# A change to a kernel

A Trainium2 kernel in raw Bass. Each change is traced through the code before it is run; then its result is given, and at the end why.

## The inputs

From the reference program:

~~~python
D_MODEL = 1024
BATCH = 1
SEQ = 256
DEPTH = 2
HEAD_DIM = 64
LRU_WIDTH = D_MODEL // 2
LRU_BLOCKS = LRU_WIDTH // HEAD_DIM
SB_HEADS = D_MODEL // 256
FOX_HEADS = D_MODEL // 256
SB_WIDTH = SB_HEADS * HEAD_DIM
FOX_WIDTH = FOX_HEADS * HEAD_DIM
D_MIX = LRU_WIDTH + SB_WIDTH + FOX_WIDTH
CONV_WIDTH = 4
LRU_C = 8.0
D_FF = 2816
Q_BLOCK = 128
N_SUB = 3
EPS = 1e-6
SPLIT_SIZES = (LRU_WIDTH, LRU_WIDTH,
               SB_WIDTH, SB_WIDTH, SB_WIDTH,
               FOX_WIDTH, FOX_WIDTH, FOX_WIDTH,
               FOX_HEADS)
N_IN = sum(SPLIT_SIZES)
SPLIT_POINTS = tuple(int(v) for v in np.cumsum(SPLIT_SIZES)[:-1])
CHUNK = 64
NEG_INF = -1e30
N_MIXERS = 4
GROUP_W = D_MODEL // N_MIXERS
D_MIX_2 = N_MIXERS * GROUP_W
POOL_WINDOWS = (2, 4, 8, 16)
N_POOL_GROUPS = len(POOL_WINDOWS)
POOL_GROUP = GROUP_W // N_POOL_GROUPS
CA_HEADS = GROUP_W // HEAD_DIM
CA_LEFT_CHUNKS = 8
CA_MAX_REL = 256
CA_REL_SIZE = CHUNK + CA_MAX_REL
SA_HEADS = GROUP_W // HEAD_DIM
def setup_inputs(seed=0):
    out = dict(first_inputs(seed))
    for name, value in second_inputs(seed + 1).items():
        if name != "x":
            out[name + "_2"] = value
    return out
def setup_inputs(seed=0):
    import zlib
    import numpy as np
    out = dict(_drawn_inputs(seed))
    spreads = {}
    factors = {'b_rgate': 8.0,
     'b_igate': 8.0,
     'g_mix_2': 3.311,
     'pool_scale_2': 4.66,
     'ca_rel_2': 2.877,
     'mla_g_cq_2': 8.0,
     'mla_g_ckv_2': 7.61,
     'g_group_2': 4.321,
     'g_ffn_2': 4.576}
    for name, (base, spread) in spreads.items():
        noise = np.random.default_rng([zlib.crc32(name.encode()), seed]).standard_normal(out[name].shape)
        drawn = base * np.exp(spread * noise) if base else spread * noise
        out[name] = jnp.asarray(drawn.astype(out[name].dtype))
    for name, factor in factors.items():
        out[name] = (out[name] * factor).astype(out[name].dtype)
    return out
~~~

## The kernel

This version passes the check below. Parts that the changes do not touch are left out, as marked.

~~~python
from contextlib import ExitStack
import numpy as np
import concourse.bass as bass
from concourse import mybir
F32 = mybir.dt.float32
F32R = mybir.dt.float32r
ALU = mybir.AluOpType
ACT = mybir.ActivationFunctionType
AX = mybir.AxisListType
D = 1024
S = 256
KD = 8
# ... lines 13 to 34 left out
VEC_SPEC = [("c", 8), ("c2", 8), ("gfinal", 8), ("t5", 4), ("lam", 8)]
# ... lines 36 to 41 left out
SUBS = [("ffn", 0, 0), ("mix1", 0, 1), ("ffn", 0, 2), ("ffn", 1, 0), ("mix1", 1, 1), ("ffn", 1, 2),
        ("mix2", 0, 0), ("ffn", 0, 1), ("mix2", 1, 0), ("ffn", 1, 1)]
NSUB = len(SUBS)
# ... lines 45 to 48 left out
FFN_AT = {n: j for j, n in enumerate(n for n in range(NSUB) if SUBS[n][0] == "ffn")}
# ... lines 50 to 53 left out
ROUNDS = {"mix1": ((0, 1, 2, 3), (6, 7, 4, 5)), "mix2": ((6, 7, 0, 1, 4, 5), (2, 3))}
OTILES = {"mix1": ((6, 0), (6, 1), (4, 0), (4, 1)), "mix2": ((6, 0), (0, 0), (6, 1), (0, 1), (4, 0), (4, 1), (2, 0), (2, 1))}
OUT0 = {1: 0, 4: 4, 6: 8, 8: 16}
ADA_AT = {"mix1": (3, 5, 8), "mix2": (1, 2, 3)}
def ada_halves(n, t):
    first = FIRST_ADA + sum(ADA_N[:n])
    halves = range(2 * ADA_N[n])
    if SUBS[n][0] == "ffn":
        at = [q for q in halves if 3 + q * (NTICK["ffn"] - 3) // len(halves) == t]
    else:
        at = [q for q in halves if ADA_AT[SUBS[n][0]][q // 2] == t]
    return [(first + q // 2, q % 2) for q in at]
def build(nc, A):
    ctx = ExitStack()
    with ctx:
        def sb(name, shape, dtype=F32):
            return ctx.enter_context(nc.sbuf_tensor(name, shape, dtype))
        def sem(name):
            return ctx.enter_context(nc.semaphore(name))
        PS = ctx.enter_context(nc.psum_tensor("PS", [128, 8, 512], F32))
        ring = sb("ring", [128, NSLOT, SLOT])
        X = sb("X", [128, KD, S])
        HH = sb("HH", [128, KD, S + 2], F32R)
        HL = sb("HL", [128, KD, S + 2], F32R)
        WH = sb("WH", [128, NSPLIT, HALF], F32R)
        WL = sb("WL", [128, NSPLIT, HALF], F32R)
        WFH = sb("WFH", [128, 2, 32], F32R)
        WFL = sb("WFL", [128, 2, 32], F32R)
        SQ = sb("SQ", [128, KD, S])
        CN = sb("CN", [128, NCONST])
        VC = sb("VC", [128, NVEC])
        MOD = sb("MOD", [128, 240])
        AB = sb("AB", [128, 96])
        SM_ = sb("SMALL", [128, 188])
        R = sb("R", [128, S])
        CB = sb("CB", [128, 2, D])
        SCR_N = 22248
        scr_at = nc.sbuf_base
        SCR = sb("SCR", [128, SCR_N])
        AH = nc.alloc_sbuf_tensor_at("AH", [128, NF, S], F32R, offset=scr_at)
        AL = nc.alloc_sbuf_tensor_at("AL", [128, NF, S], F32R, offset=scr_at + 4 * NF * S)
        s_slot = [sem(f"s_slot{i}") for i in range(NSLOT)]
        s_const, s_const_rest, s_vec, s_xload = sem("s_const"), sem("s_const_rest"), sem("s_vec"), sem("s_xload")
        s_gates, s_mlaw, s_poolw = sem("s_gates"), sem("s_mlaw"), sem("s_poolw")
        s_t5, s_toe_sa, s_toe_ca, s_out = sem("s_t5"), sem("s_toe_sa"), sem("s_toe_ca"), sem("s_out")
        s_hi, s_lo, s_half = sem("s_hi"), sem("s_lo"), sem("s_half")
        s_c, s_cmm, s_cb, s_mod = sem("s_c"), sem("s_cmm"), sem("s_cb"), sem("s_mod")
        s_astep, s_dstep = sem("s_astep"), sem("s_dstep")
        s_xt, s_x0, s_sq, s_ss, s_r = sem("s_xt"), sem("s_x0"), sem("s_sq"), sem("s_ss"), sem("s_r")
# ... lines 103 to 109 stand in the diff
        s_prep, s_wfh, s_zero1, s_zero2 = sem("s_prep"), sem("s_wfh"), sem("s_zero1"), sem("s_zero2")
        s_proj = sem("s_proj")
        s_asc, s_amx, s_aex = sem("s_asc"), sem("s_amx"), sem("s_aex")
        s_atr, s_apt, s_apv = sem("s_atr"), sem("s_apt"), sem("s_apv")
        s_gnsq, s_gnss, s_gnr = sem("s_gnsq"), sem("s_gnss"), sem("s_gnr")
        s_gny, s_gnh, s_gnl = sem("s_gny"), sem("s_gnh"), sem("s_gnl")
        s_u, s_gate, s_gelusq, s_gelup, s_sig, s_lrut, s_lrue = (sem("s_" + k) for k in (
            "u", "gate", "gelusq", "gelup", "sig", "lrut", "lrue"))
        s_om, s_mult, s_ylru = sem("s_om"), sem("s_mult"), sem("s_ylru")
        s_wf, s_fabs, s_fln, s_F = sem("s_wf"), sem("s_fabs"), sem("s_fln"), sem("s_F")
        s_fxsq, s_fxss, s_fxr, s_fox = sem("s_fxsq"), sem("s_fxss"), sem("s_fxr"), sem("s_fox")
        s_z, s_zl, s_zs, s_cum, s_ze, s_spv, s_fsel = (sem("s_" + k) for k in ("z", "zl", "zs", "cum", "ze", "spv", "fsel"))
        s_tk, s_relu, s_wsum, s_sel = sem("s_tk"), sem("s_relu"), sem("s_wsum"), sem("s_sel")
        s_savt, s_sav, s_krp, s_gcq, s_msq, s_mss, s_mr, s_rq, s_mn, s_rope, s_qkr = (sem("s_" + k) for k in (
            "savt", "sav", "krp", "gcq", "msq", "mss", "mr", "rq", "mn", "rope", "qkr"))
        s_mq, s_mk, s_mv, s_mkv, s_mlamask, s_zcak = (sem("s_" + k) for k in ("mq", "mk", "mv", "mkv", "mlamask", "zcak"))
        s_t5mm, s_t5c, s_pmix, s_poolmm = (sem("s_" + k) for k in ("t5mm", "t5c", "pmix", "poolmm"))
        s_o, s_oss, s_od, s_ot, s_oh, s_ol = (sem("s_" + k) for k in ("o", "oss", "od", "ot", "oh", "ol"))
        s_op2, s_xp = sem("s_op2"), sem("s_xp")
        def const(name, n=None, rows=128):
            n = n or dict(CONST_SPEC)[name]
            return CN[0:rows, CONST[name]:CONST[name] + n]
        def vec(name, i=0, n=1):
            return VC[:, VEC[name] + i:VEC[name] + i + n]
        ident, ones, bd, ntri, partner, rev, causal, nones = (const(n) for n in (
            "ident", "ones", "bd", "ntri", "partner", "rev", "causal", "nones"))
        eps = const("eps")
        one = const("one")
        chunk_of = (const("chunk")[:, 128:256], const("chunk")[:, 0:256])
        def v3(ap, a):
            return ap.rearrange("p (a s) -> p a s", a=a)
        def pair(b):
            return v3(PS[:, b, :], 2)
        units, UNIT0 = [], []
        for n, (kind, l, j) in enumerate(SUBS):
            UNIT0.append(len(units))
            if kind == "mix1":
                units += [(A[f"win{l}"][i], HALF) for i in range(8)] + [(A[f"winv{l}"][i], HALF) for i in range(2)]
                units += [(A[f"wout{l}"][i], HALF) for i in range(4)]
            elif kind == "mix2":
                units += [(A[f"win2_{l}"][i], HALF) for i in range(4)] + [(A[f"win2kv_{l}"], HALF // 2)]
                units += [(A[f"win2_{l}"][i], HALF) for i in (4, 5, 6)] + [(A[f"win2v_{l}"], HALF), (A[f"win2_{l}"][7], HALF)]
                units += [(A[f"wout2_{l}"][i], HALF) for i in range(4)]
            else:
                up, down = (f"up{l}{j // 2}", f"down{l}{j // 2}") if n < 6 else (f"ffn13_{l}", f"ffn2_{l}")
                units += [(A[up][i], HALF) for i in range(NF)] + [(A[down][i], HALF) for i in range(11)]
        UNIT0.append(len(units))
        loads = [("ada", i) for i in range(FIRST_ADA)] + [("unit", 0)]
        for n in range(NSUB):
# ... lines 159 to 181 left out
        G6 = SCR[:, 2 * NF * S:2 * NF * S + 1536].rearrange("p (i s) -> p i s", i=6)
# ... lines 183 to 194 left out
        Scratch.at = max(Scratch.at, 2 * NF * S + 1536)
# ... lines 196 to 202 left out
        FT = SQ[:, 0:2, :]
# ... lines 204 to 209 left out
        YH = nc.alloc_sbuf_tensor_at("YH", [128, KD, S], F32R, offset=scr_at)
        YL = nc.alloc_sbuf_tensor_at("YL", [128, KD, S], F32R, offset=scr_at + 4 * KD * S)
        P2_SM = [scr(1024) for _ in range(2)]
        PT2 = v3(scr(1024), 2)
        RL = [P2_SM[1], SQ[:, :, :].rearrange("p a s -> p (a s)")]
# ... lines 215 to 231 left out
        Scratch.at = max(Scratch.at, 2 * NF * S + 1536)
# ... lines 233 to 240 left out
        CAK = SQ[:, 0:4, :]
        OT = [SQ[:, 4 + i, :] for i in range(4)]
# ... lines 243 to 286 left out
        def turn_bank(n, o):
            return 6 + o % 2 if SUBS[n][0] == "mix1" else 7
        def up_bank(f):
            return 2 + 2 * f if f < 2 else (7, 0, 1, 2, 3)[(f - 2) % 5]
        def gains_of(n):
            return f"gmix{SUBS[n][1]}" if SUBS[n][0] == "mix1" else f"ggroup{SUBS[n][1]}"
        block = ctx.enter_context(nc.Block())
        @block.sync
        def _(e):
            e.dma_start(VC[:, :], A["vecs"]).then_inc(s_vec, 16)
            e.dma_start(CN[:, 0:FIRST], A["consts"][:, 0:FIRST]).then_inc(s_const, 16)
            e.dma_start(x_rows, A["x"].rearrange("(t p) d -> p t d", p=128)).then_inc(s_xload, 16)
            for p, (kind, i) in enumerate(loads):
                if p >= NSLOT:
                    was, j = loads[p - NSLOT]
                    if was == "ada":
                        e.wait_ge(s_mod, j + 1)
                    else:
                        e.wait_ge(s_lo, 2 * j + 2)
                if kind == "ada":
                    name, j = ada_source(i)
                    e.dma_start(ring[:, p % NSLOT, :], A[name][j]).then_inc(s_slot[p % NSLOT], 16)
                else:
                    source, n = units[i]
                    e.dma_start(ring[:, p % NSLOT, 0:2 * n], source).then_inc(s_slot[p % NSLOT], 16)
                if p == 14:
                    e.dma_start(CN[:, FIRST:], A["consts"][:, FIRST:]).then_inc(s_const_rest, 16)
            for t in range(2):
                for g in range(2):
                    e.wait_ge(s_proj, 40 + 2 * t + g + 1)
                    e.dma_start(A["out"][128 * t:128 * t + 128, 512 * g:512 * g + 512],
                                OUT[:, t, 512 * g:512 * g + 512]).then_inc(s_out, 16)
            e.wait_ge(s_out, 64)
        @block.gpsimd
        def _(e):
            def toeplitz(dst, table, landed_sem):
                for c in range(4):
                    a, kt = 64 * (c % 2), c // 2
                    q0 = 64 * c - 128 * kt
                    src = bass.AP(tensor=table.tensor, offset=table.offset, ap=[[1, 64], [320, 4], [1, 256 - 64 * c]])
                    e.dma_start(dst[kt][a:a + 64, :, q0:], src).then_inc(landed_sem, 16)
            for buf in (FQ, FK, SBK, LX[:, :, 0:3]):
                e.memset(buf, 0.0).then_inc(s_zero1, 1)
            e.wait_ge(s_zero1, 2)
            for rows in (FQ[64:68, :, :], FK[96:100, :, :]):
                e.dma_start(rows.rearrange("p a s -> p (a s)"), A["onehead"]).then_inc(s_fsel, 16)
            def square_sums(m):
                for c in range(1, KD - 1):
                    e.wait_ge(s_sq, 8 * m + c + 1)
# ... lines 336 to 351 stand in the diff
                def step(ins):
                    nonlocal count
                    count += 1
                    ins.then_inc(s_pstep, 1)
                    e.wait_ge(s_pstep, count)
                def ts(out, a, c1, c2, op0, op1=None):
                    return e.tensor_scalar(out, a, c1, c2, op0) if op1 is None else e.tensor_scalar(out, a, c1, c2, op0, op1)
                e.wait_ge(s_lamr, 1)
                step(e.tensor_tensor(s_, x, s_, ALU.mult))
                step(e.tensor_tensor(q_, s_, s_, ALU.mult))
                step(ts(p_, q_, 1.0 / 15, 1.0 / 13, ALU.mult, ALU.add))
                for m in (11, 9, 7, 5, 3, 1):
                    step(e.tensor_tensor(p_, p_, q_, ALU.mult))
                    step(ts(p_, p_, 1.0 / m, None, ALU.add))
                step(e.tensor_tensor(p_, p_, s_, ALU.mult))
                step(ts(p_, p_, 2.0, None, ALU.mult))
                step(e.tensor_tensor(p_, p_, z, ALU.add))
                for l in range(2):
                    ts(spl[:, 8 * l:8 * l + 4], p_[:, 4 * l:4 * l + 4], 8.0, None, ALU.mult)
                    ts(spl[:, 8 * l + 4:8 * l + 8], p_[:, 4 * l:4 * l + 4], -8.0, None, ALU.mult)
                    last = ts(SM_[:, 156 + l:157 + l], vec(f"gqk{l}"), 0.125, None, ALU.mult)
                last.then_inc(s_prep, 1)
                for l in range(2):
                    e.wait_ge(s_wfa, l + 1)
                    e.tensor_tensor(WFL[:, l, :], vec(f"wf{l}", 0, 32), WFH[:, l, :].bitcast(F32), ALU.subtract).then_inc(s_wfh, 1)
            square_sums(0)
# ... lines 378 to 384 stand in the diff
                    e.dma_start(SW2[:, 0:1536], A[f"mla{l}"]).then_inc(s_mlaw, 16)
                    e.dma_start(SW2[:, 1536:1792], A[f"poolw{l}"]).then_inc(s_poolw, 16)
                    row = A[f"pscale{l}"]
                    e.dma_start(PSR, bass.AP(tensor=row.tensor, offset=row.offset, ap=[[0, 128], [1, 256]])).then_inc(s_poolw, 16)
                    if l == 1:
                        e.wait_ge(s_asc, ATT0[6] + 6)
                    toeplitz(TCA, A[f"carel{l}"], s_toe_ca)
                    e.wait_ge(s_wsum, 2 * l + 2)
                    e.memset(CAK, 0.0).then_inc(s_zcak, 1)
                if n == 5:
                    for buf in (QH, KH, SAK, IK, PU, *TSA):
                        e.memset(buf, 0.0).then_inc(s_zero2, 1)
                    for buf in TCA:
                        e.memset(buf, -BIG).then_inc(s_zero2, 1)
                    e.wait_ge(s_zero2, 9)
                    for i, buf in enumerate((QH, KH)):
                        e.dma_start(buf[96:99, :, :].rearrange("p a s -> p (a s)"), A["mlamask"][i]).then_inc(s_mlamask, 16)
                    e.wait_ge(s_t5c, 1)
                    e.dma_start(A["t5rel"], SW2[0:4, 0:320]).then_inc(s_t5, 16)
                    e.wait_ge(s_t5, 16)
                    toeplitz(TSA, A["t5rel"], s_toe_sa)
                square_sums(n + 1)
        @block.tensor
        def _(e):
            def mm(out, lhsT, rhs, start=True, stop=True, skip=False):
                return e.matmul(out, lhsT, rhs, start=start, stop=stop, skip_group_check=skip)
            def spread_c(v):
                for g in range(2):
                    for k in range(4):
                        j = KD * v + 4 * g + k
                        last = mm(PS[:, 2 + 2 * v + g, 128 * k:128 * k + 128], ca_of(j).to_broadcast([128, 128]), ident)
                    last.then_inc(s_cmm, 1)
            def cols(i, n, out, first):
                wh, wl = (v3(w, KD) for w in half_of(i))
                e.wait_ge(s_hi, i + 1)
                for k in range(KD):
                    if first:
                        e.wait_ge(s_hl, 8 * n + k + 1)
                    mm(out, wh[:, k, :], HH[:, k, 0:S], start=k == 0, stop=False)
                    mm(out, wh[:, k, :], HL[:, k, 0:S], start=False, stop=False)
                e.wait_ge(s_lo, i + 1)
                for k in range(KD):
                    last = mm(out, wl[:, k, :], HH[:, k, 0:S], start=False, stop=k == KD - 1)
                last.then_inc(s_half, 1)
            def sum_squares(m):
                e.wait_ge(s_psum, 6 * m + 6)
                if m > 0:
                    e.wait_ge(s_r, m)
                mm(PS[:, 6, 0:256], ones, SQ[:, KD - 2, :], start=True, stop=False)
                e.wait_ge(s_sq, 8 * m + 8)
                mm(PS[:, 6, 0:256], ones, SQ[:, KD - 1, :], start=False, stop=True).then_inc(s_ss, 1)
            def early(n, p, b):
                i = 2 * UNIT0[n] + p
                wh, wl = (v3(w, KD) for w in half_of(i))
                out = PS[:, b, 0:S + 2]
# ... lines 440 to 567 left out
            def mixer1(n):
# ... lines 569 to 579 left out
                def forget():
                    wfh, wfl = v3(WFH[:, l, :], KD), v3(WFL[:, l, :], KD)
                    e.wait_ge(s_wfh, 2)
                    for k in range(KD):
                        mm(PS[0:4, 6, 0:256], wfh[:, k, :], HH[:, k, 0:S], start=k == 0, stop=False)
                        mm(PS[0:4, 6, 0:256], wfh[:, k, :], HL[:, k, 0:S], start=False, stop=False)
                    for k in range(KD):
                        last = mm(PS[0:4, 6, 0:256], wfl[:, k, :], HH[:, k, 0:S], start=False, stop=k == KD - 1)
# ... lines 588 to 594 left out
                def fox_score(t):
                    s3 = score_bank(n, (2, 4)[t], t)
                    per = 4 // (t + 1)
                    for h in range(0, 4, per):
                        mm(s3[:, h:h + per, 128 * t:128 * t + 128], ident,
                           causal.rearrange("p (o k) -> p o k", o=1).to_broadcast([128, per, 128]), start=True, stop=False, skip=True)
# ... lines 601 to 631 left out
                def stick_sums(p):
                    e.wait_ge(s_zs, 2 * l + p + 1)
                    for h in (2 * p, 2 * p + 1):
# ... lines 635 to 637 left out
                        last = mm(v3(c, 3)[:, 0:3:2, :], ident,
                                  const("sbpos").rearrange("p (o k) -> p o k", o=1).to_broadcast([128, 2, 128]),
# ... lines 640 to 695 left out
            def mixer2(n):
# ... lines 697 to 699 left out
                def latent(u, b, freed):
                    e.wait_ge(s_proj, p0 + freed)
                    out = PS[:, b, 0:256]
                    for i in range(2):
# ... lines 704 to 706 left out
                        for k in range(4):
                            mm(out, wh[:, k, :], HH[:, 4 * i + k, 0:S], start=i == 0 and k == 0, stop=False)
                            mm(out, wh[:, k, :], HL[:, 4 * i + k, 0:S], start=False, stop=False)
                        e.wait_ge(s_lo, h + 1)
                        for k in range(4):
                            last = mm(out, wl[:, k, :], HH[:, 4 * i + k, 0:S], start=False, stop=i == 1 and k == 3)
# ... lines 713 to 774 left out
                def sa_score(a, t):
# ... lines 776 to 779 left out
                    for h in range(0, 4, 512 // m):
                        per = 512 // m
                        mm(s3[:, h:h + per, :], ident, WK[t][:, 0:m].rearrange("p (o k) -> p o k", o=1).to_broadcast([128, per, m]),
# ... lines 783 to 916 left out
            sum_squares(NSUB)
            for t in range(2):
                for g in range(2):
                    for j in range(4):
                        c = 4 * g + j
                        e.wait_ge(s_xn, 80 + c + 1)
                        last = e.transpose(PS[:, 2 * t + g, 128 * j:128 * j + 128], SQ[:, c, 128 * t:128 * t + 128], ident)
                    last.then_inc(s_xt, 1)
        @block.scalar
        def _(e):
# ... lines 927 to 945 left out
            def gained(m, c):
                e.wait_ge(s_x, 8 * m - 7 + c)
                if c == 0:
                    e.wait_ge(s_ab, m + 1)
                    shift = MOD[:, 24 * m:24 * m + 8].rearrange("p (k o) -> p k o", o=1).to_broadcast([128, KD, 2])
                    e.activation(HH[:, :, S:S + 2], shift, ACT.Copy)
                e.activation(HH[:, c, 0:S], X[:, c, :], ACT.Copy, scale=AB[:, 8 * m + c:8 * m + c + 1]).then_inc(s_yh, 1)
            def square(m, c):
                e.activation(SQ[:, c, :], X[:, c, :], ACT.Square).then_inc(s_sq, 1)
            def norm(m):
                e.wait_ge(s_ss, m + 1)
                step(e.activation(R[:, :], PS[:, 6, 0:256], ACT.Ln, bias=eps, scale=1.0 / D))
                e.activation(R[:, :], R[:, :], ACT.Exp, scale=-0.5).then_inc(s_r, 1)
                if 0 < m < NSUB:
                    hi_half(2 * UNIT0[m] + 3)
            def normalised(m):
                for c in range(KD):
                    e.wait_ge(s_xn, 8 * m + c + 1)
# ... lines 964 to 967 left out
                    e.activation(HH[:, c, 0:S], SQ[:, c, :], ACT.Identity, bias=MOD[:, 24 * m + c:24 * m + c + 1],
                                 scale=1.0).then_inc(s_hh, 1)
            def renewed(n, c):
                if c == KD - 1:
                    hi_half(2 * (UNIT0[n + 1] + 1))
                if n + 1 < NSUB:
# ... lines 974 to 1018 left out
            def tile_out(n, o):
                at, t = OTILES[SUBS[n][0]][o - OUT0[n]]
                e.wait_ge(s_ot, o + 1)
                for c in range(2):
                    last = e.activation(YH[:, at + c, 128 * t:128 * t + 128], PS[:, turn_bank(n, o), 256 + 128 * c:384 + 128 * c], ACT.Copy,
                                        scale=vec(gains_of(n), at + c))
# ... lines 1025 to 1276 left out
            for c in range(KD):
                e.wait_ge(s_xt, c + 1)
                e.activation(X[:, c, :], PS[:, c % 6, 0:256], ACT.Copy).then_inc(s_x0, 1)
# ... lines 1280 to 1284 left out
            for i in range(2):
                e.activation(WFH[:, i, :], vec(f"wf{i}", 0, 32), ACT.Copy).then_inc(s_wfa, 1)
            norm(0)
            normalised(0)
            hi(0)
            for n, (kind, l, _) in enumerate(SUBS):
# ... lines 1291 to 1294 left out
                elif kind == "mix2":
                    mixer2(n)
                else:
                    ffn(n)
                norm(n + 1)
            for t in range(2):
                for g in range(2):
                    e.wait_ge(s_xt, 8 + 2 * t + g + 1)
                    e.activation(OUT[:, t, 512 * g:512 * g + 512], PS[:, 2 * t + g, :], ACT.Copy).then_inc(s_proj, 1)
        @block.vector
        def _(e):
            count = {"step": 0}
            def step(ins):
                count["step"] += 1
                ins.then_inc(s_dstep, 1)
                e.wait_ge(s_dstep, count["step"])
            def ts(out, a, s1, s2, op0, op1):
                return e.tensor_scalar(out, a, s1, s2, op0) if s2 is None else e.tensor_scalar(out, a, s1, s2, op0, op1)
            def tt(out, a, b, op):
                return e.tensor_tensor(out, a, b, op)
            def stt(out, a, s, b, op0, op1):
                return e.scalar_tensor_tensor(out=out, in0=a, scalar=s, in1=b, op0=op0, op1=op1)
            def lo_half(i):
                u = i // 2
                if u >= len(units):
                    return
                w = units[u][1]
                wh, wl = half_of(i)
                e.wait_ge(s_hi, i + 1)
                tt(wl, slot_of(("unit", u))[:, w * (i % 2):w * (i % 2) + w], wh.bitcast(F32), ALU.subtract).then_inc(s_lo, 1)
            def lo(u):
                lo_half(2 * u)
                lo_half(2 * u + 1)
            def ada_half(i, j):
                if j == 0:
                    e.wait_ge(*landed(("ada", i)))
                bias = vec(f"bada{i // 36}", 2 * (i % 36) + j) if i < 72 else vec(f"bmod{(i - 72) // 24}", 2 * ((i - 72) % 24) + j)
                w = slot_of(("ada", i))[:, D * j:D * j + D]
                ins = e.tensor_tensor_reduce(out=w, in0=w, in1=CB[:, 0 if i < 72 else 1, :], scale=1.0, scalar=bias, op0=ALU.mult, op1=ALU.add,
                                             accum_out=MOD[:, 2 * i + j:2 * i + j + 1])
                if j == 1:
                    ins.then_inc(s_mod, 1)
            def ada(n, t):
                for i, j in ada_halves(n, t):
                    ada_half(i, j)
            def gains(m):
                g = vec(f"gnorm{m // 3}", 8 * (m % 3), 8) if m < 6 else vec((f"g2mix{(m - 6) // 2}", f"gffn{(m - 6) // 2}")[m % 2], 0, 8)
                e.wait_ge(s_mod, 12 * m + 8)
                stt(AB[:, 8 * m:8 * m + 8], MOD[:, 24 * m + 8:24 * m + 16], 1.0, g, ALU.add, ALU.mult).then_inc(s_ab, 1)
# ... lines 1344 to 1350 stand in the diff
                    e.wait_ge(s_hh, 8 * m + k + 1)
                    stt(HL[:, k, 0:S], SQ[:, k, :], MOD[:, 24 * m + k:24 * m + k + 1], HH[:, k, 0:S].bitcast(F32), ALU.add,
                        ALU.subtract).then_inc(s_hl, 1)
            def gained(m, c):
                e.wait_ge(s_yh, 8 * m - 7 + c)
                if c == 0:
                    shift = MOD[:, 24 * m:24 * m + 8].rearrange("p (k o) -> p k o", o=1).to_broadcast([128, KD, 2])
                    tt(HL[:, :, S:S + 2], shift, HH[:, :, S:S + 2].bitcast(F32), ALU.subtract)
                stt(HL[:, c, 0:S], X[:, c, :], AB[:, 8 * m + c:8 * m + c + 1], HH[:, c, 0:S].bitcast(F32), ALU.mult,
                    ALU.subtract).then_inc(s_yl, 1)
            def early(n, u, out):
                e.wait_ge(s_r, n + 1)
                e.wait_ge(s_half, 2 * (UNIT0[n] + u) + 2)
                b = PS[:, 2 + 2 * u:4 + 2 * u, :]
                e.tensor_copy(SM_[:, 160 + 2 * u:162 + 2 * u].rearrange("p (a o) -> p a o", o=1), b[:, :, S:S + 1])
                tt(out, b[:, :, 0:S], R.rearrange("p (o s) -> p o s", o=1).to_broadcast([128, 2, S]), ALU.mult).then_inc(s_early, 1)
            def gates(n):
                gcol = MOD[:, 24 * n + 16:24 * n + 24]
                e.wait_ge(s_mod, 12 * n + 12)
                if n < 6 and SUBS[n][0] == "ffn":
                    step(ts(gcol, gcol, 1.0, 0.5, ALU.add, ALU.mult))
                elif n < 6:
                    step(ts(gcol, gcol, 1.0, None, ALU.add, None))
                if n + 1 < NSUB:
                    gains(n + 1)
            def residual(n, c):
                e.wait_ge(*summed(n, c))
                banks = (4, 5, 0, 1, 2, 3)
                stt(X[:, c, :], PS[:, banks[c % 6], 0:256], MOD[:, 24 * n + 16 + c:24 * n + 17 + c], X[:, c, :], ALU.mult,
                    ALU.add).then_inc(s_x, 1)
            def down(n):
                kind = SUBS[n][0]
                gates(n)
                first = NTICK[kind] - depth_of(n) // 2
                for t in range(first, NTICK[kind]):
                    lo(UNIT0[n] + t + 1)
                    for c in ends_in(n, t - first):
                        residual(n, c)
                        if n + 1 < NSUB:
                            gained(n + 1, c)
                    ada(n, t)
            def ffn(n):
                j = FFN_AT[n]
                for f in range(NF):
# ... lines 1395 to 1400 stand in the diff
                            ALU.mult).then_inc(s_glu, 1)
                        if f == 0:
                            lo_half(2 * UNIT0[n] + 4)
                            normalised(n)
                            lo_half(2 * UNIT0[n] + 5)
                    else:
                        lo(UNIT0[n] + f + 1)
                        e.wait_ge(s_silu, NF * j + f + 1)
                        tt(G6[:, 3 + f % 3, :], PS[:, up_bank(f), 256:512], G6[:, f % 3, :], ALU.mult).then_inc(s_glu, 1)
                    e.wait_ge(s_ah, NF * j + f + 1)
                    tt(AL[:, f, :], G6[:, 3 + f % 3, :], AH[:, f, :].bitcast(F32), ALU.subtract).then_inc(s_al, 1)
                    ada(n, f)
                down(n)
            def diagonal(n, o):
                e.wait_ge(s_oss, o + 1)
                if o >= OUT0[n] + 2:
                    e.wait_ge(s_ot, o - 1)
                ts(DG[o % 2], ident, SM_[:, 114 + o % 2:115 + o % 2], None, ALU.mult, None).then_inc(s_od, 1)
            def tile_rest(n, o):
                at, t = OTILES[SUBS[n][0]][o - OUT0[n]]
                q = slice(128 * t, 128 * t + 128)
                e.wait_ge(s_oh, o + 1)
                for c in range(2):
                    last = stt(YL[:, at + c, q], PS[:, turn_bank(n, o), 256 + 128 * c:384 + 128 * c], vec(gains_of(n), at + c),
                               YH[:, at + c, q].bitcast(F32), ALU.mult, ALU.subtract)
                last.then_inc(s_ol, 1)
            def partial(n, c):
                e.wait_ge(*summed2(n, 0, c))
                stt(X[:, c, :], out_bank2(n, 0, c), MOD[:, 24 * n + 16 + c:24 * n + 17 + c], X[:, c, :], ALU.mult,
                    ALU.add).then_inc(s_xp, 1)
            def mixer1(n):
                l = SUBS[n][1]
                u0 = UNIT0[n]
                a0, r0, p0, o0 = ATT0[n], TR0[n], PROJ0[n], OUT0[n]
                cw, cbv = VEC[f"convw{l}"], VEC[f"convb{l}"]
                F0, F1 = FT[0:4, 0, :], FT[0:4, 1, :]
                def conv(i):
                    e.wait_ge(s_proj, p0 + i // 2 + 1)
                    step(ts(U[:, i, :], LX[:, i, 3:259], VC[:, cw + 12 + i:cw + 13 + i], VC[:, cbv + i:cbv + i + 1],
                            ALU.mult, ALU.add))
                    for j in (2, 1):
                        step(stt(U[:, i, :], LX[:, i, j:j + 256], VC[:, cw + 4 * j + i:cw + 4 * j + i + 1], U[:, i, :],
                                 ALU.mult, ALU.add))
                    stt(U[:, i, :], LX[:, i, 0:256], VC[:, cw + i:cw + i + 1], U[:, i, :], ALU.mult, ALU.add).then_inc(s_u, 1)
                def head_norms():
                    sq = v3(FSQ, 4)
                    e.wait_ge(s_fxr, l + 1)
                    for dst, c, g in ((FQ, 0, SM_[:, 156 + l:157 + l]), (FK, 2, vec(f"gqk{l}", 1))):
                        for par in range(2):
                            a = slice(64 * par, 64 * par + 64)
                            last = stt(dst[0:64, par:4:2, :], FXR[a, c:c + 2, :], g[a, :], sq[a, c:c + 2, :], ALU.mult, ALU.mult)
                    last.then_inc(s_fox, 1)
                def maxima(t):
                    e.wait_ge(s_asc, a0 + t + 1)
                    e.tensor_reduce(stat[t][:, 0:4], score_bank(n, (2, 4)[t], t), AX.X, ALU.max, negate=True).then_inc(s_amx, 1)
                def fox_tile(t):
                    st = stat[t]
                    e.wait_ge(s_aex, a0 + t + 1)
                    step(e.reciprocal(st[:, 12:16], st[:, 8:12]))
                    e.wait_ge(s_apv, a0 + t + 1)
                    tt(v3(OT[t], 4), v3(PS[:, 6 + t, 0:256], 4),
                       st[:, 12:16].rearrange("p (h o) -> p h o", o=1).to_broadcast([128, 4, 64]), ALU.mult).then_inc(s_o, 1)
                def stick_tile(t):
                    e.wait_ge(s_spv, 2 * l + t + 1)
                    e.tensor_copy(OT[2 + t], PS[:, 2 + t, 0:256]).then_inc(s_o, 1)
                def stick_softplus(p):
                    s_ = SBS[p]
                    e.wait_ge(s_zl, 2 * l + p + 1)
                    step(stt(s_, PS[:, 2 + 2 * p:4 + 2 * p, 0:384], 0.0, SBL[p], ALU.max, ALU.add))
                    for h in range(2):
                        diag = v3(s_[:, h, :], 3)[:, 0:3:2, :]
                        last = tt(diag, diag, const("sb01").rearrange("p (o k) -> p o k", o=1).to_broadcast([128, 2, 128]), ALU.mult)
# ... lines 1473 to 1478 stand in the diff
                lo_half(2 * u0 + 5)
                early(n, 1, LX[:, 2:4, 3:259])
                conv(0)
                conv(1)
                lo(u0 + 3)
                conv(2)
                conv(3)
                lo(u0 + 4)
                ada(n, 3)
                e.wait_ge(s_gelusq, l + 1)
                step(ts(GT, GT, 0.044715, 1.0, ALU.mult, ALU.add))
                tt(GT, GT, LG, ALU.mult).then_inc(s_gelup, 1)
                lo(u0 + 5)
                e.wait_ge(s_sig, 4 * l + 4)
                tt(U, U, G[:, :, 1, :], ALU.mult)
                ada(n, 5)
                e.wait_ge(s_wf, l + 1)
                step(ts(F0, PS[0:4, 6, 0:256], VC[0:4, VEC[f"bf{l}"]:VEC[f"bf{l}"] + 1], None, ALU.add, None))
                stt(F1, F0, -1.0, F0, ALU.mult, ALU.max).then_inc(s_fabs, 1)
                e.wait_ge(s_lrut, l + 1)
                tt(GT, GT, LG, ALU.mult)
                lo(u0 + 6)
                q = G[:, :, 0, :]
                e.wait_ge(s_lrue, l + 1)
                step(tt(q, AA, AA, ALU.mult))
                stt(TT, q, 1.0, TT, ALU.add, ALU.mult).then_inc(s_om, 1)
                e.wait_ge(s_fln, l + 1)
                step(stt(F0, F0, 0.0, F1, ALU.min, ALU.subtract))
                step(e.tensor_tensor_scan(F1, F0, F0, 0.0, ALU.add, ALU.bypass))
                e.wait_ge(s_zero1, 4)
                every = F1.rearrange("p (o s) -> p o s", o=1).to_broadcast([4, 4, 256])
                ts(FK[64:68, :, :], every, -1.0, None, ALU.mult, None)
                ts(FQ[96:100, :, :], every, 1.0, None, ALU.mult, None).then_inc(s_F, 1)
                e.wait_ge(s_mult, l + 1)
                step(tt(TT, TT, U, ALU.mult))
                for i in range(3):
                    e.tensor_tensor_scan(U[:, i, :], AA[:, i, :], TT[:, i, :], 0.0, ALU.mult, ALU.add)
                step(e.tensor_tensor_scan(U[:, 3, :], AA[:, 3, :], TT[:, 3, :], 0.0, ALU.mult, ALU.add))
                lo(u0 + 7)
                tt(LG, U, GT, ALU.mult).then_inc(s_ylru, 1)
                head_norms()
                lo(u0 + 8)
                maxima(0)
                maxima(1)
                lo(u0 + 9)
                e.wait_ge(s_gnr, l + 1)
                for k in range(4):
                    stt(LG[:, k, :], LG[:, k, :], vec(f"gmix{l}", k), GT[:, 0, :], ALU.mult, ALU.mult).then_inc(s_gny, 1)
                stick_softplus(0)
# ... lines 1528 to 1558 left out
                for c in range(KD):
                    e.wait_ge(*summed2(n, 1, c))
                    stt(X[:, c, :], out_bank2(n, 1, c), MOD[:, 24 * n + 16 + c:24 * n + 17 + c], X[:, c, :], ALU.mult,
# ... lines 1562 to 1567 left out
            def mixer2(n):
# ... lines 1569 to 1597 left out
                def key_turn():
# ... lines 1599 to 1604 left out
                    tt(KH[64:96, :, :], k1.rearrange("p (o s) -> p o s", o=1).to_broadcast([32, 4, 256]),
                       k2.rearrange("p (o s) -> p o s", o=1).to_broadcast([32, 4, 256]), ALU.add).then_inc(s_qkr, 1)
# ... lines 1607 to 1611 left out
                    step(tt(ROT[:, 256:512], PS[:, 2, 256:512], sin, ALU.mult))
                    for h in range(4):
                        a = 32 * h
                        last = tt(QH[64:96, h, :], ROT[a:a + 32, 0:256], ROT[a:a + 32, 256:512], ALU.add)
                    last.then_inc(s_qkr, 1)
                def latent_norm():
                    e.wait_ge(s_mr, l + 1)
                    stt(CKV, CKV, vec(f"gckv{l}"), MSQ[:, 3, :], ALU.mult, ALU.mult).then_inc(s_mn, 1)
                def maxima2(a, t, scaled=False):
                    st = stat[a % 2]
                    e.wait_ge(s_asc, a + 1)
                    ins = e.tensor_reduce(st[:, 0:4], score_bank(n, 2, t), AX.X, ALU.max, negate=True)
                    if scaled:
                        step(ins)
                        e.wait_ge(s_rq, l + 1)
                        ins = ts(st[:, 4:8], st[:, 0:4], rq[:, t:t + 1], None, ALU.mult, None)
                    ins.then_inc(s_amx, 1)
                def tile_free(o):
                    if o >= o0 + 4:
                        e.wait_ge(s_ot, o - 3)
                def attended2(a, o):
                    st = stat[a % 2]
                    e.wait_ge(s_aex, a + 1)
                    step(e.reciprocal(st[:, 12:16], st[:, 8:12]))
                    e.wait_ge(s_apv, a + 1)
                    tile_free(o)
                    tt(v3(OT[o % 4], 4), v3(PS[:, 6, 0:256], 4),
                       st[:, 12:16].rearrange("p (h o) -> p h o", o=1).to_broadcast([128, 4, 64]), ALU.mult).then_inc(s_o, 1)
                def pooled(t, o):
                    e.wait_ge(s_poolmm, 2 * l + t + 1)
                    tile_free(o)
                    tt(OT[o % 4], PS[:, 6, 0:256], PSR, ALU.mult).then_inc(s_o, 1)
                def pool_sums(part):
                    cnt = v3(const("cnt"), 2)
                    if part == 0:
                        e.wait_ge(s_zero2, 9)
                        e.wait_ge(s_proj, p0 + 7)
                        e.wait_ge(s_tk, 6 * (l + 1))
                        e.wait_ge(s_qkr, 2 * (l + 1))
                        tt(PW[:, :, 1:272], PU[:, :, 1:272], PU[:, :, 0:271], ALU.add)
                        step(e.memset(PW[:, :, 0:1], 0.0))
                        tt(U2[0:64, 0, :], PW[0:64, 0, 16:272], cnt[0:64, 0, :], ALU.mult)
                        step(tt(P2[:, :, 3:272], PW[:, :, 3:272], PW[:, :, 1:270], ALU.add))
                        tt(U2[64:128, 0, :], P2[64:128, 0, 16:272], cnt[64:128, 0, :], ALU.mult)
                    else:
                        step(tt(PW[:, 1, 7:272], P2[:, 1, 7:272], P2[:, 1, 3:268], ALU.add))
                        tt(U2[0:64, 1, :], PW[0:64, 1, 16:272], cnt[0:64, 1, :], ALU.mult)
                        step(tt(P2[:, 1, 16:272], PW[:, 1, 16:272], PW[:, 1, 8:264], ALU.add))
                        step(tt(U2[64:128, 1, :], P2[64:128, 1, 16:272], cnt[64:128, 1, :], ALU.mult))
# ... lines 1661 to 1666 stand in the diff
                lo_half(2 * u0 + 5)
                early(n, 1, IQ[:, 2:4, :])
                ada(n, 1)
                lo(u0 + 3)
                ada(n, 2)
                lo(u0 + 4)
                ada(n, 3)
                key_turn()
                index_sum(0)
                largest(0, (0,))
                lo(u0 + 5)
                query_turn()
                largest(0, (1, 2))
                index_sum(1)
                lo(u0 + 6)
                latent_norm()
                largest(0, (3, 4, 5))
                lo(u0 + 7)
                maxima2(a0, 0, True)
                largest(0, (6, 7))
                selected(0)
                lo(u0 + 8)
                maxima2(a0 + 1, 1, True)
                pool_sums(0)
                pool_sums(1)
                attended2(a0, o0)
                largest(1, (0, 1, 2))
                pooled(0, o0 + 1)
                lo(u0 + 9)
                diagonal(n, o0)
                maxima2(a0 + 2, 0)
                diagonal(n, o0 + 1)
                largest(1, (3, 4))
                attended2(a0 + 1, o0 + 2)
                largest(1, (5,))
                tile_rest(n, o0)
                diagonal(n, o0 + 2)
                largest(1, (6, 7))
                selected(1)
                pooled(1, o0 + 3)
                lo(u0 + 10)
                tile_rest(n, o0 + 1)
                diagonal(n, o0 + 3)
                attended2(a0 + 2, o0 + 4)
                tile_rest(n, o0 + 2)
                diagonal(n, o0 + 4)
                maxima2(a0 + 3, 1)
                tile_rest(n, o0 + 3)
                lo(u0 + 11)
                tile_rest(n, o0 + 4)
# ... lines 1717 to 1740 left out
                for c in range(KD):
                    e.wait_ge(*summed2(n, 1, c))
                    stt(X[:, c, :], out_bank2(n, 1, c), MOD[:, 24 * n + 16 + c:24 * n + 17 + c], X[:, c, :], ALU.mult,
# ... lines 1744 to 1755 left out
            stt(SM_[:, 128:136], vec("lam", 0, 8), -1.0, vec("lam", 0, 8), ALU.mult, ALU.max).then_inc(s_lam, 1)
# ... lines 1757 to 1759 left out
            ts(SM_[:, 128:136], vec("lam", 0, 8), -1.0, 0.0, ALU.mult, ALU.max)
# ... lines 1761 to 1767 left out
            norm(0)
# ... lines 1769 to 1783 left out
            norm(NSUB)
# ... lines 1785 to 1825 left out
def lay_out(a):
# ... lines 1827 to 1843 left out
    col("gfinal", a["g_final_2"])
# ... lines 1845 to 1936 left out
~~~

## The check

Each version is built for the chip and then run in the instruction-level simulator with its race detector on. The run must end, and the outputs must be finite and agree with the reference within bounds. A version can fail by a data race, a semaphore race, a deadlock, NaN or inf, wrong values, a read of memory that it has not written, or a refusal by the build. The simulator fills memory that was never written with NaN and refuses most reads of bytes that still belong to an earlier tile.

## Change 1, to the kernel above

~~~diff
--- before.py
+++ after.py
@@ -103,7 +103,6 @@
         s_xn, s_hh, s_hl = sem("s_xn"), sem("s_hh"), sem("s_hl")
         s_ab, s_yh, s_yl, s_psum, s_free, s_early = (sem("s_" + k) for k in ("ab", "yh", "yl", "psum", "free", "early"))
         s_pstep, s_lamr = sem("s_pstep"), sem("s_lamr")
-        s_xa = sem("s_xa")
         s_silu, s_glu, s_ah, s_al = sem("s_silu"), sem("s_glu"), sem("s_ah"), sem("s_al")
         s_op, s_x = sem("s_op"), sem("s_x")
         s_lam, s_lame, s_wfa = sem("s_lam"), sem("s_lame"), sem("s_wfa")
@@ -336,16 +335,6 @@
                     if c > 1:
                         e.wait_ge(s_psum, 6 * m + c - 1)
                     e.tensor_tensor(SQ[:, c, :], SQ[:, c - 1, :], SQ[:, c, :], ALU.add).then_inc(s_psum, 1)
-            def norm(m):
-                e.wait_ge(s_r, m + 1)
-                for k in range(KD):
-                    gain = AB[:, 8 * m + k:8 * m + k + 1].to_broadcast([128, S])
-                    e.tensor_tensor(SQ[:, k, :], X[:, k, :], gain, ALU.mult).then_inc(s_xa, 1)
-                    if k > 0:
-                        e.wait_ge(s_xa, 8 * m - 8 + k)
-                        e.tensor_tensor(SQ[:, k - 1, :], SQ[:, k - 1, :], R[:, :], ALU.mult).then_inc(s_xn, 1)
-                e.wait_ge(s_xa, 8 * m)
-                e.tensor_tensor(SQ[:, KD - 1, :], SQ[:, KD - 1, :], R[:, :], ALU.mult).then_inc(s_xn, 1)
             def softplus():
                 z, x, s_, q_, p_ = SM_[:, 128:136], SM_[:, 136:144], SM_[:, 164:172], SM_[:, 172:180], SM_[:, 180:188]
                 count = 0
@@ -378,7 +367,7 @@
             softplus()
             for n, (kind, l, _) in enumerate(SUBS):
                 if n > 0:
-                    norm(n)
+                    e.wait_ge(s_xn, 8 * n + 1)
                 if kind == "mix1":
                     e.dma_start(SW1[:, :], A[f"gates{l}"]).then_inc(s_gates, 16)
                 if kind == "mix2":
@@ -1344,7 +1333,7 @@
             def norm(m):
                 e.wait_ge(s_r, m + 1)
                 for c in range(KD):
-                    gain = AB[:, c:c + 1] if m < NSUB else vec("gfinal", c)
+                    gain = AB[:, 8 * m + c:8 * m + c + 1] if m < NSUB else vec("gfinal", c)
                     stt(SQ[:, c, :], X[:, c, :], gain, R[:, :], ALU.mult, ALU.mult).then_inc(s_xn, 1)
             def normalised(m):
                 for k in range(KD):
@@ -1395,6 +1384,7 @@
                     if n > 0 and f < 2:
                         if f == 0:
                             lo(UNIT0[n] + 1)
+                            norm(n)
                         early(n, f, G6[:, 4 * f:4 * f + 2, :])
                         e.wait_ge(s_silu, NF * j + f + 1)
                         stt(G6[:, 3 + f, :], G6[:, 4 * f + 1, :], SM_[:, 161 + 2 * f:162 + 2 * f], G6[:, 4 * f, :], ALU.add,
@@ -1473,6 +1463,7 @@
                     last.then_inc(s_zs, 1)
                 e.wait_ge(s_zero1, 4)
                 lo(u0 + 1)
+                norm(n)
                 early(n, 0, LX[:, 0:2, 3:259])
                 lo_half(2 * u0 + 4)
                 normalised(n)
@@ -1661,6 +1652,7 @@
                         tt(U2, U2, PU[:, :, 16:272], ALU.subtract).then_inc(s_pmix, 1)
                 ts(SM_[:, 120:122], vec(f"gcq{l}", 0, 2), float(96 ** -0.5), None, ALU.mult, None).then_inc(s_gcq, 1)
                 lo(u0 + 1)
+                norm(n)
                 early(n, 0, IQ[:, 0:2, :])
                 lo_half(2 * u0 + 4)
                 normalised(n)
~~~

### Trace

1. The diff, hunk by hunk.
 - Semaphore `s_xa` is deleted.
 - The gpsimd `norm(m)` is deleted. It waited on `s_r`, read X, AB and R, wrote SQ[:, 0..7], and incremented `s_xa` and `s_xn`.
 - In the gpsimd loop, for n > 0, `norm(n)` becomes `e.wait_ge(s_xn, 8 * n + 1)`.
 - In the vector `norm`, the gain for m < NSUB becomes `AB[:, 8 * m + c:8 * m + c + 1]`.
 - Vector `norm(n)` is called in `ffn` (n > 0, f == 0), `mixer1` and `mixer2`, each time after the lo of unit u0+1 and before the first `early`.

2. Is every sub normalised exactly once? SUBS has ten entries. n = 0 is ffn and keeps the outside `norm(0)`. The ffn subs n = 2, 3, 5, 7, 9 meet `if n > 0 and f < 2` and then `if f == 0`, so one call each. The mix1 subs 1 and 4 and the mix2 subs 6 and 8 call it once. `norm(NSUB)` stays for m = 10. The `s_xn` totals are therefore 8 after m = 0, 16 after m = 1, 48 after m = 5, 80 after m = 9 and 88 at the end. The consumers wait for 8m+c+1, and PE waits for 80+c+1. These agree.

3. Can different increments now meet one `s_xn` wait? All increments are vector instructions issued in order, m ascending and c ascending. The gpsimd wait for n = 1 is 9, first met by the c = 0 product of m = 1; for n = 5 it is 41; for n = 9 it is 73. Formerly two engines incremented the semaphore; now one does. No ambiguity arises.

4. Is the gain written and visible? `gains(m)` writes AB[:, 8m:8m+8] on the vector engine and increments `s_ab`. The Trainium skill's VectorE page warns that a same-engine read after write is not made safe by the pipeline flush, so program order alone is not enough. Scalar `gained(m, 0)` waits `s_ab >= m+1` and then increments `s_yh`; vector `gained(m, 0)` waits `s_yh >= 8m-7`. For m = 1 that is 1, for m = 9 it is 65. The vector engine also waits `s_r >= m+1`, which follows the scalar work that waited on `s_ab`. The last columns are 72..79 for m = 9, inside the 96 of AB. For m = 0 the index is the old one.

5. Is X visible to the vector read? `residual` writes X[:, c] with `s_x`. Scalar `gained` waits `s_x >= 8m-7+c` before its `s_yh` increment, and for c = 7 that is 8m, all eight chunks of the previous sub. Scalar `norm(m)` follows the PE sum, whose squares come from X. The `s_r` wait therefore comes after the X writes. Some call sites inside the mixers are left out, but the removed gpsimd `norm` itself rested on `s_r` alone to read X. The printed chain squares → sum → `s_r` closes it for the new reader.

6. Can the vector write to SQ hit a pending reader or writer? The gpsimd `square_sums(m)` does c = 1..6, six `s_psum` increments per m. PE waits `s_psum >= 6m+6`, then `s_sq >= 8m+8`, multiplies ones by SQ[:, 6] and SQ[:, 7], and increments `s_ss`. PE matmuls complete in program order by the skill's TensorE page, so `s_ss` covers both reads. Scalar waits `s_ss >= m+1`, and `s_r` fires from the Exp that writes R. The vector wait `s_r >= m+1` therefore follows every square, every partial sum, both PE reads and the write of R.

7. Who reads the new SQ next? Scalar `normalised` waits `s_xn >= 8m+c+1` and writes HH. Vector `normalised` waits `s_hh >= 8m+k+1` before reading SQ[:, k], so the vector's own read after write passes through scalar's completion. The eight products write disjoint chunks and need no step between them.

8. Does the vector engine wait in a cycle? For `norm(n)` to be reached, `lo(u0 + 1)` needs `s_hi >= 2u0+4`. Scalar `renewed` does `hi_half(2u0+2)` at the last chunk, and scalar `norm` does `hi_half(2u0+3)` right after `s_r`, before the sub's own code. So both halves precede any scalar wait on `s_xn`. `norm` then needs `s_r >= n+1`, which `early` already demanded. Whether scalar next takes `normalised` or something waiting on `s_early`, the vector engine supplies `s_xn` first and does not wait on scalar between. In `mixer1` the preceding `s_zero1 >= 4` comes from the gpsimd prologue. No cycle appears.

9. Does gpsimd lose an order it had? Its removed waits are `s_r >= n+1` and the `s_xa` ones. The replacement is met only after a vector instruction that itself followed `s_r >= n+1`, so SW1, SW2, the n = 5 memsets and the pscale load start no earlier relative to the preceding sub. For n = 5 the value is 41, reached in ffn 5 at f == 0; the nine `s_zero2` increments and the t5 work follow, ahead of mix2 at n = 6. Gpsimd is blocked only on the vector engine, and the vector path up to `norm(n)` waits on nothing gpsimd issues after that point.

10. Could the CAK memset (SQ[:, 0:4]) hit the vector products, since gpsimd waits only for the first of eight? That wait alone leaves chunks 1..3 open. The memset is preceded by `e.wait_ge(s_wsum, 2 * l + 2)`. The increment of `s_wsum` is in omitted lines, but it concerns the mixer's index sums, which depend on projections of the normalised HH and HL; those exist only after scalar read each normalised chunk. The later `square_sums(n + 1)` waits on `s_sq` of the next m, after scalar has overwritten the chunks it read.

11. Is R overwritten too early? Scalar rewrites R in `norm(n+1)`, after its own `normalised(n)` waited for all eight `s_xn`. `early` still reads R on the vector engine as before. Operands of the new call are fp32 SBUF at partition 0 with a [128, 1] scalar, which is legal for VectorE. The product order, X times gain and then R, is the same as the removed one.

12. Weighing: no fault was followed to a failure. The riskiest new access is the vector write of SQ[:, c] after gpsimd and PE used SQ, closed by `e.wait_ge(s_r, m + 1)`. The second is the gpsimd memset of CAK behind a one-chunk wait, closed by its `s_wsum` wait. The forecast is that the version passes with unchanged values.

Verdict before the run: it passes the check (chance of passing: 92 in 100).

### Result

The version passed the check.

## Why change 1 passed

A near version failed with a data race:

~~~text
RaceCondition: Single-core race (core 0)
WRITE(SCR) without proper synchronization with prior op READ(AL_50) which is PE instruction #1572, but this WRITE is only synchronized with PE instructions through #1552. The current op is SDMA packets on SWDGE queue 0 (qPoolDynamic) engines 0,1,2,3,4,5,6,7,8,9,10,11,12,13,14,15 (#2 on engine 0).
Prior Instruction I-2858 :  PE Matmult out=[dt.float32@PS_set+2560:[[4096, 128], [1, 256]]] in=[dt.float32r@AL_50_set+1536:[[5632, 128], [1, 256]], dt.float32r@WH_set:[[4096, 128], [1, 128]]] start_tensor_calc=False stop_tensor_calc=False tile_size=(128, 128) tile_position=(0, 0) 
[cut]
~~~

From that version to this one:

~~~diff
--- before.py
+++ after.py
@@ -367,4 +367,6 @@
             softplus()
             for n, (kind, l, _) in enumerate(SUBS):
+                if n > 0:
+                    e.wait_ge(s_xn, 8 * n + 1)
                 if kind == "mix1":
                     e.dma_start(SW1[:, :], A[f"gates{l}"]).then_inc(s_gates, 16)
~~~

The change removes gpsimd's `norm`, and with it `e.wait_ge(s_r, m + 1)` ahead of the loop's transfers. At n = 1 gpsimd's last work before the loop's transfers is then `square_sums(1)`, whose last square wait is `s_sq >= 15`, chunk 6. Nothing there covers chunk 7.

The near version lacks exactly the two lines `if n > 0:` and `e.wait_ge(s_xn, 8 * n + 1)`. Its message shows a qPoolDynamic write to SCR, ordered with PE only through #1552, against #1572 reading AL_50, which lies over SCR, `4 * NF * S` bytes past its base. The output offset 2560 is bank 5; under `banks[c % 6]` that is chunk 1 or 7, so likely chunk 7. The write is likely the `SW1` load at n = 1; SW1's place is not printed.

The added wait closes this: the ninth `s_xn` comes from the vector product after `s_r >= 2`. `s_r` follows `s_ss`, whose second matmul waits `s_sq >= 16`, so chunk 7 has been summed, added to X and squared. The residual and square ordering is partly in left-out lines.

The deciding rule, that a DMA's write to reused bytes needs a wait reaching the last reader on another engine, comes from the message and the code.

On a chip. No chip run of this version is shown, and a pass in the simulator leaves that open.

The trace in hindsight. The forecast was right. Step 9 decided it, by noting that the replacement wait comes after `s_r >= n+1`; it did not name the AL reads or the chunk 7 gap in `square_sums`.

Step 6 misorders the PE: it "waits `s_psum >= 6m+6`, then `s_sq >= 8m+8`, multiplies"; the SQ[:, 6] matmul comes before the `s_sq` wait. Its conclusion stands.

Step 9's "Gpsimd is blocked only on the vector engine" holds for the new wait but is false for the loop: it also waits on `s_sq` from scalar, on `s_zero2` and `s_t5` from its own memsets and transfer, and on `s_asc` and `s_wsum`, whose increments are not printed.

Step 10 rests on left-out `s_wsum` lines, and steps 5, 8 and 11 partly on left-out scalar code. The pass settles in the simulator their doubts on X, the cycle, CAK and R.

To carry over. When a change moves compute off a queue that also issues DMAs into reused scratch, check which remaining wait on that queue reaches the scratch's last reader, the final chunk included.
